# A change to a kernel

A Trainium2 kernel in raw Bass. Each change is traced through the code before it is run; then its result is given, and at the end why.

## The inputs

From the reference program:

~~~python
D_MODEL = 2048
BATCH = 1
SEQ = 256
DEPTH = 1
CHUNK = 64
Q_BLOCK = 128
MIX_WIDTH = D_MODEL
MLA_HEADS = 8
MLA_Q_RANK = 512
MLA_KV_RANK = 256
MLA_NOPE_DIM = 128
MLA_ROPE_DIM = 64
MLA_V_DIM = 128
FOX_HEADS = 8
FOX_HEAD_DIM = 128
D_FF = 5632
MACARON_WEIGHT = 0.5
ROPE_THETA = 10000.0
EPS = 1e-6
N_MOD = 9
FOX_WIDTH = FOX_HEADS * FOX_HEAD_DIM
IN_SIZES = (MLA_Q_RANK, MLA_KV_RANK, MLA_ROPE_DIM, FOX_WIDTH, FOX_WIDTH, FOX_WIDTH, FOX_HEADS)
IN_WIDTH = sum(IN_SIZES)
IN_OFFSETS = tuple(int(v) for v in np.cumsum(IN_SIZES)[:-1])
kernel_name = "hybrid_mla_fox_macaron_adaln_block"
_drawn_inputs = setup_inputs
def setup_inputs(seed: int = 0) -> dict:
    key = jax.random.key(seed)
    ks = jax.random.split(key, 32)
    f32 = jnp.float32
    L, D = DEPTH, D_MODEL
    def w(k, shape, fan_in, mult=1.0):
        return jax.random.normal(k, shape, f32) * (mult * fan_in ** -0.5)
    def gain(k, dim):
        return 1.0 + 0.05 * jax.random.normal(k, (L, dim), f32)
    return {
        "x": jax.random.normal(ks[0], (BATCH, SEQ, D), f32),
        "c": jax.random.normal(ks[1], (BATCH, D), f32),
        "w_ada": w(ks[2], (L, D, N_MOD * D), D, 0.5),
        "b_ada": 0.02 * jax.random.normal(ks[3], (L, N_MOD * D), f32),
        "g_ffn1_pre": gain(ks[4], D),
        "g_ffn1_post": gain(ks[5], D),
        "w1_gate": w(ks[6], (L, D, D_FF), D),
        "w1_up": w(ks[7], (L, D, D_FF), D),
        "w1_down": w(ks[8], (L, D_FF, D), D_FF),
        "g_mix_pre": gain(ks[9], D),
        "g_mix_post": gain(ks[10], D),
        "w_in": w(ks[11], (L, D, IN_WIDTH), D),
        "b_forget": jax.random.uniform(ks[12], (L, FOX_HEADS), f32, 1.0, 4.0),
        "g_q_a": gain(ks[13], MLA_Q_RANK),
        "w_uq": w(ks[14], (L, MLA_Q_RANK, MLA_HEADS * (MLA_NOPE_DIM + MLA_ROPE_DIM)), MLA_Q_RANK),
        "g_kv_a": gain(ks[15], MLA_KV_RANK),
        "w_ukv": w(ks[16], (L, MLA_KV_RANK, MLA_HEADS * (MLA_NOPE_DIM + MLA_V_DIM)), MLA_KV_RANK),
        "w_o": w(ks[17], (L, MIX_WIDTH, D), MIX_WIDTH),
        "g_ffn2_pre": gain(ks[18], D),
        "g_ffn2_post": gain(ks[19], D),
        "w2_gate": w(ks[20], (L, D, D_FF), D),
        "w2_up": w(ks[21], (L, D, D_FF), D),
        "w2_down": w(ks[22], (L, D_FF, D), D_FF),
    }
def setup_inputs(seed=0):
    import zlib
    import numpy as np
    out = dict(_drawn_inputs(seed))
    spreads = {}
    factors = {'g_ffn1_pre': 5.306,
     'g_ffn1_post': 6.992,
     'g_mix_pre': 3.447,
     'g_mix_post': 3.882,
     'g_q_a': 8.0,
     'g_kv_a': 6.447,
     'g_ffn2_pre': 5.647,
     'g_ffn2_post': 8.0}
    for name, (base, spread) in spreads.items():
        noise = np.random.default_rng([zlib.crc32(name.encode()), seed]).standard_normal(out[name].shape)
        drawn = base * np.exp(spread * noise) if base else spread * noise
        out[name] = __import__('jax').numpy.asarray(drawn.astype(out[name].dtype))
    for name, factor in factors.items():
        out[name] = (out[name] * factor).astype(out[name].dtype)
    return out
~~~

## The kernel

This version passes the check below. Parts that the changes do not touch are left out, as marked.

~~~python
from contextlib import ExitStack
import numpy as np
import concourse.bass as bass
from concourse import mybir
F32 = mybir.dt.float32
F32R = mybir.dt.float32r
BF16 = mybir.dt.bfloat16
ALU = mybir.AluOpType
ACT = mybir.ActivationFunctionType
AX_X = mybir.AxisListType.X
P = 128
SEQ = 256
TT = SEQ // P
D = 2048
KD = D // P
FF = 5632
Q_RANK, KV_RANK = 512, 256
NOPE, ROPE, DV = 128, 64, 128
# ... lines 19 to 21 left out
N_MOD = 9
IN_WIDTH = Q_RANK + KV_RANK + ROPE + 3 * HEADS * P + HEADS
NB = 512
# ... lines 25 to 42 left out
OPEN = 8
# ... lines 44 to 55 left out
class Block:
# ... lines 57 to 68 left out
    def half(self, u):
        return divmod(self.a + u, KD)
def make_plan():
# ... lines 72 to 93 left out
    tp, owner = {}, []
    def fills(name, n, by):
        tp[name] = len(owner)
        owner.extend((by * n)[:n])
    for f in ("1", "2"):
# ... lines 99 to 102 left out
        if f == "1":
            fills("modmix", 4, "va")
# ... lines 105 to 110 left out
    taken = [(o, owner[:n + 1].count(o)) for n, o in enumerate(owner)]
    return pl, tp, taken, order
def build(nc, A, const, out):
    pl, tp, taken, order = make_plan()
    ctx = ExitStack()
    with ctx:
        def sb(name, shape, dt=F32):
            return ctx.enter_context(nc.sbuf_tensor(name, shape, dt))
        def sem(name):
            return ctx.enter_context(nc.semaphore(name))
        mod = sb("mod", [P, N_MOD * KD])
        a_col = sb("a_col", [P, KD])
# ... lines 123 to 127 left out
        with nc.sbuf_tensor("raw", [P, RING, 2, NB], F32) as raw:
# ... lines 129 to 135 left out
        tmp = sb("tmp", [P, 2, NB])
        h_hi = sb("h_hi", [P, KD, SEQ], F32R)
        h_lo = sb("h_lo", [P, KD, SEQ], F32R)
        with ExitStack() as mix:
            def mx(name, shape, dt=F32):
                return mix.enter_context(nc.sbuf_tensor(name, shape, dt))
            qa_hi = mx("qa_hi", [P, Q_RANK // P, SEQ], F32R)
            qa_lo = mx("qa_lo", [P, Q_RANK // P, SEQ], F32R)
            ka_hi = mx("ka_hi", [P, KV_RANK // P, SEQ], F32R)
            ka_lo = mx("ka_lo", [P, KV_RANK // P, SEQ], F32R)
            fqk = mx("fqk", [P, 2 * HEADS, SEQ])
            fv = mx("fv", [P, TT, HEADS * P])
            v_mla = mx("v_mla", [P, TT, HEADS * DV])
            qnT = mx("qnT", [P, HEADS, SEQ])
            knT = mx("knT", [P, HEADS, SEQ])
            qrT = mx("qrT", [P, HEADS // 2, SEQ])
            krT = mx("krT", [P, 2, SEQ])
# ... lines 153 to 156 left out
            cumT = mx("cumT", [P, SEQ], BF16)
        chunk = SEQ
        with ExitStack() as start:
            start_acc = start.enter_context(nc.sbuf_tensor("start_acc", [P, 2, 2, NB], F32))
            start.enter_context(nc.sbuf_tensor("start_gap", [P, 8 * chunk], F32))
# ... lines 162 to 164 left out
        hid_hi = sb("hid_hi", [P, FF // P, SEQ], F32R)
        hid_lo = sb("hid_lo", [P, FF // P, SEQ], F32R)
# ... lines 167 to 192 left out
        tps = ctx.enter_context(nc.psum_tensor("tps", [P, 2, NB], F32))
# ... lines 194 to 205 left out
        t_full = sem("t_full")
        t_taken = {"v": sem("t_taken_v"), "a": sem("t_taken_a")}
        t_hi = sem("t_hi")
        h_ready = sem("h_ready")
# ... lines 210 to 224 left out
        chunk_scaled = sem("chunk_scaled")
        chunk_hi = sem("chunk_hi")
        chunk_lo = sem("chunk_lo")
        c_ready = sem("c_ready")
        gain_ready = sem("gain_ready")
# ... lines 230 to 260 left out
        XN = {"ffn1": 0, "mix": DB, "ffn2": 2 * DB}
        HR = {"ffn1": 0, "mix": 8, "qa": 16, "kv": 18, "ffn2": 19}
        TH = {}
        n_th = 0
        for k, n in (("mod1", 8), ("hid1", 2 * FB), ("modmix", 8), ("qa", 2), ("kv", 1), ("mod2", 8), ("hid2", 2 * FB)):
            TH[k] = n_th
            n_th += n
        XB = D // 2
        GATE = {"ffn1": 0, "mix": 1, "ffn2": 2}
        N_ATT = 2 * HEADS
        RUNS = {"gu1": [(b, 1) for b in range(OPEN_FF, FB)], "gu2": [(b, 1) for b in range(1, 5)] + [(5, FB - 5)]}
        def start_weight(w):
            for b in pl["pre"] + pl["gu1"]:
                if w < b.w_end:
# ... lines 275 to 281 stand in the diff
            if cp in (4, 5):
                return pair[(FIRST[name].g + 1) % 2][:, cp - 4, :]
            return tps[:, fill_of(name, cp) % 2, :]
        def fill_of(name, cp):
            return tp[name] + (cp if cp < 2 or name == "mod1" else cp - 4)
        def piece_full(name, cp):
            if 2 <= cp < 6:
                return turned, TURNED[name] + cp - 1
            return t_full, fill_of(name, cp) + 1
        def piece_scaled(name, cp):
            who = "va"[cp % 2]
            if 2 <= cp < 6:
                return scaled[who], TURNED[name] // 2 + cp // 2
            return t_taken[who], taken[fill_of(name, cp)][1]
# ... lines 296 to 301 left out
        def _(sp):
# ... lines 303 to 312 left out
            def stream(b, unit, i=0, per=0, per_w=0):
                for n, (kind, u) in enumerate(b.seq):
# ... lines 315 to 317 left out
                    else:
                        half, j = b.half(u)
                        load(b.r + n, ada[:, j, 2 * half:2 * half + 2, :])
# ... lines 321 to 327 left out
            def start_unit(w):
                turn, at, half = w // (2 * OPEN), w // 2 % OPEN, w % 2
                v = A["w1_up" if at % 2 else "w1_gate"].rearrange("(k p) n -> p k n", p=P)
                k, c0 = 4 * turn + 2 * half, at // 2 * NB
# ... lines 332 to 354 left out
            for f, gu, down in (("1", "gu1", "down1"), ("2", "gu2", "down2")):
# ... lines 356 to 360 left out
                for start, count in RUNS[gu]:
                    b = pl[gu][start]
                    if count == 1:
                        stream(b, gate_up(wg, wu, start))
                        continue
# ... lines 366 to 414 left out
        def _(act):
            def hi_unit(b, u, i=0, per=0, per_w=0, n=NB):
# ... lines 417 to 420 left out
                if b is pl["win"][1]:
                    act.wait_ge(forget_w_landed, 16)
                    nc.scalar.activation(w_hi[:, w % HI_RING, :, n:n + HEADS], forget[:, 2 * u:2 * u + 2, :], ACT.Copy)
                nc.scalar.activation(w_hi[:, w % HI_RING, :, 0:n], raw[:, r % RING, :, 0:n], ACT.Copy).then_inc(hi_ready, 1)
            def square_x(k, n):
# ... lines 426 to 431 left out
                nc.scalar.activation((tmp if n % 2 else s)[:, :, :].rearrange("p a b -> p (a b)"), x[:, t, c],
# ... lines 433 to 435 left out
            def normalise(k, tiles=(1,)):
                act.wait_ge(ref_ready, k + 1)
                for h in range(DB):
                    c = slice(h * NB, (h + 1) * NB)
                    for t in tiles:
                        nc.scalar.activation(y[:, t, c], x[:, t, c], ACT.Copy,
                                             scale=rstd[:, t:t + 1]).then_inc(xn_ready_a if t else xn_ready, 1)
            def root(k, width=D, t=slice(0, TT)):
                act.wait_ge(ms_ready, k + 1)
                nc.scalar.activation(rstd[:, t], total[:, t], ACT.Abs_reciprocal_sqrt, bias=eps[:],
                                     scale=1.0 / width).then_inc(rstd_ready, 1)
            def hi_piece(cp, dst):
                nc.scalar.activation(dst[:, 2 * cp:2 * cp + 2, :],
                                     tmp[:, cp % 2, :].rearrange("p (c t) -> p c t", c=2),
                                     ACT.Copy).then_inc(t_hi, 1)
            def hi_mod(name, cp, dst):
                act.wait_ge(t_taken["v"], taken[tp[name] + cp][1])
# ... lines 453 to 459 left out
            def act_piece(cp, name, h0, v):
                if cp % 2:
                    if cp > 1:
                        act.wait_ge(h_ready, h0 + cp - 1)
                    act.wait_ge(*piece_full(name, cp))
                    for c in range(2):
                        k, half = 2 * cp + c, slice(c * SEQ, (c + 1) * SEQ)
                        ins = nc.scalar.activation(tmp[:, cp % 2, half], piece_bank(name, cp)[:, half], ACT.Identity,
                                                   bias=mod[:, v * KD + k:v * KD + k + 1], scale=a_col[:, k:k + 1])
                    ins.then_inc(piece_scaled(name, cp)[0], 1)
                if cp == 0:
                    act.wait_ge(chunk_scaled, CHUNK0[name])
                    nc.scalar.activation(h_hi[:, 0, :], tmp[:, 0, 0:SEQ], ACT.Copy).then_inc(chunk_hi, 1)
                    act.wait_ge(*piece_scaled(name, cp))
                    nc.scalar.activation(h_hi[:, 1, :], tmp[:, 0, SEQ:], ACT.Copy).then_inc(t_hi, 1)
                    return
                act.wait_ge(*piece_scaled(name, cp))
                hi_piece(cp, h_hi)
            def modulate_piece(cp, h0, v):
                t0 = tp["mod1"]
                if cp > 1:
                    act.wait_ge(h_ready, h0 + cp - 1)
                act.wait_ge(t_full, t0 + cp + 1)
                act.wait_ge(gain_ready, cp // 2 + 1)
                for c in range(2):
                    k, half = 2 * cp + c, slice(c * SEQ, (c + 1) * SEQ)
                    ins = nc.scalar.activation(tmp[:, cp % 2, half], tps[:, (t0 + cp) % 2, half], ACT.Identity,
                                               bias=mod[:, v * KD + k:v * KD + k + 1], scale=a_col[:, k:k + 1])
                ins.then_inc(t_taken["a"], 1)
                act.wait_ge(t_taken["a"], taken[t0 + cp][1])
                hi_piece(cp, h_hi)
            def silu(b, i=0, per_w=0, per_g=0, t_prev=None, per_t=0, w=8):
                act.wait_ge(w_used, plus(b.w + w, i, per_w))
                if t_prev is not None:
                    act.wait_ge(t_full, plus(t_prev, i, per_t))
# ... lines 495 to 497 left out
            def hi_hid(t0, c0, i=0, per_t=0):
                for k in range(2):
                    act.wait_ge(t_full, plus(t0 + k + 1, i, per_t))
                    nc.scalar.activation(hid_hi[:, bass.ds(c0 + 2 * k, 2), :],
                                         tps[:, (t0 + k) % 2, :].rearrange("p (c t) -> p c t", c=2),
                                         ACT.Copy).then_inc(t_hi, 1)
            def gate_row(dst, t0, j0, n):
                for j in range(n):
                    act.wait_ge(t_full, t0 + j + 1)
                    nc.scalar.activation(dst[:, (j0 + j) * NB:(j0 + j + 1) * NB], tps[:, (t0 + j) % 2, :],
                                         ACT.Copy).then_inc(t_taken["a"], 1)
# ... lines 509 to 514 left out
            def branch_end(b, k_y, half, k_x=None, following=None):
                warm_root()
                for t in range(TT):
                    if t == 0:
                        act.wait_ge(half_used, half)
# ... lines 520 to 543 left out
            act.dma_start(fz[:, 0, 0, :], A["b_forget"].rearrange("(o h) -> o h", o=1).to_broadcast([P, HEADS])).then_inc(forget_landed, 16)
            act.wait_ge(c_landed, 16)
            nc.scalar.activation(c_col[:, 1, :], c_col[:, 0, :], ACT.Silu).then_inc(c_ready, 1)
            for n in range(4):
                square_x(N_X0, n)
            root(N_X0)
            act.wait_ge(cols_full, 1)
            normalise(N_X0, (0, 1))
            def start_hi(w):
                b, u = start_weight(w)
                hi_unit(b, u)
            def put_back(v):
                act.drain()
                for t in range(TT):
# ... lines 558 to 564 stand in the diff
            start_hi(3)
            for v in range(4 * OPEN):
                turn, at = v // OPEN, v % OPEN
                if v < 4 * OPEN - 2:
                    start_hi(2 * v + 4)
                    start_hi(2 * v + 5)
                if turn < 3:
                    act.wait_ge(w_used, 2 * v + 2)
                    for t in range(TT):
                        ins = nc.scalar.activation(partial(v)[:, t, :], pair[v % 2][:, t, :], ACT.Copy)
                    ins.then_inc(evac[v % 2], 1)
                elif at % 2 == 0:
                    t0 = tp["hid1"] + at
                    if at:
# ... lines 579 to 584 left out
                if turn < 3 and at == OPEN - 2:
                    for cp in (2 * turn + 2, 2 * turn + 3):
                        modulate_piece(cp, HR["ffn1"], 0)
            for f, gu, down in (("1", "gu1", "down1"), ("2", "gu2", "down2")):
                first = pl[gu][0]
                if f == "2":
                    normalise(N_XM)
                    modulate("mod2", HR["ffn2"], 6, first)
# ... lines 593 to 611 left out
                for n, b in enumerate(pl[down]):
                    for u in range(22):
                        if n == 0 and u < 2:
                            continue
# ... lines 616 to 624 left out
                modulate("modmix", HR["mix"], 3, win[0])
                def stage(b, dst, scale=1.0):
                    act.wait_ge(w_used, b.w_end)
                    for t in range(TT):
                        ins = nc.scalar.activation(dst(t), pair[b.g % 2][:, t, :], ACT.Copy, scale=scale)
# ... lines 630 to 638 left out
                for n in range(1, 8):
                    for u in range(8):
# ... lines 641 to 644 left out
                        if (n, u) == (4, 2):
                            act.wait_ge(fz_v, 1)
                            nc.scalar.activation(fz[:, 3], fz[:, 2], ACT.Exp, scale=-1.0).then_inc(fz_a, 1)
# ... lines 648 to 650 left out
                        if (n, u) == (6, 1):
                            act.wait_ge(sel_landed, 16 * 4)
                            nc.scalar.activation(sel_b[:], sel[:], ACT.Copy, scale=-FOX_SCALE).then_inc(sel_ready, 1)
# ... lines 654 to 684 left out
                for n in range(1, N_ATT + 6):
                    m = n - 6
                    if m >= 0:
                        act.wait_ge(o_full, m + 1)
                        nc.scalar.activation(h_hi[:, (m + HEADS) % N_ATT, :], mps[:, m % 2, 0:SEQ],
                                             ACT.Copy).then_inc(ohi_ready, 1)
                    m = n - 1
                    if m < N_ATT:
# ... lines 693 to 696 left out
                        if m >= 4:
                            act.wait_ge(t_full, tp["pt"] + m - 3)
                        for t in range(TT):
                            k0, k1 = (0, P) if t == 0 else (P, 3 * P)
                            ins = nc.scalar.activation(prob[:, m % 4, k0:k1], bank[:, k0:k1], ACT.Exp,
                                                       bias=nbias[:, m % 2, t:t + 1], scale=-1.0,
# ... lines 703 to 705 left out
                    if 0 <= m < N_ATT:
                        act.wait_ge(t_full, tp["pt"] + m + 1)
                        if m >= 2:
                            act.wait_ge(o_full, m - 1)
                        nc.scalar.activation(probT[:, m % 2, :], tps[:, (tp["pt"] + m) % 2, 0:3 * P],
                                             ACT.Copy).then_inc(t_taken["a"], 1)
# ... lines 712 to 715 left out
                for n, b in enumerate(wo):
                    for u in range(8):
                        if n == 0 and u < 5:
                            continue
# ... lines 720 to 724 left out
        def _(dve):
            def lo_unit(b, u, i=0, per=0, per_w=0, n=NB):
                r, w = b.r_of(u), b.w + u
                dve.wait_ge(hi_ready, plus(w + 1, i, per_w))
                if b is pl["win"][1]:
                    nc.vector.tensor_tensor(w_lo[:, r % RING, :, n:n + HEADS], forget[:, 2 * u:2 * u + 2, :],
                                            w_hi[:, w % HI_RING, :, n:n + HEADS], ALU.subtract)
                nc.vector.tensor_tensor(w_lo[:, r % RING, :, 0:n], raw[:, r % RING, :, 0:n],
                                        w_hi[:, w % HI_RING, :, 0:n], ALU.subtract).then_inc(raw_used, 1)
            def ada_unit(b, n, a):
                r, (half, j) = b.r + n, b.half(a)
                dve.wait_ge(raw_landed[r % RING], landed(r))
                into = acc[:, 0:2, :]
                if j == 0:
                    if not any(2 * half == first for first, _, _ in GROUPS):
# ... lines 740 to 750 left out
            def row_sums(q):
# ... lines 752 to 756 left out
                nc.vector.tensor_reduce(part_sum[:, at:at + 4 * DB], acc[:, 2, :].rearrange("p (b j) -> p b j", j=32),
                                        AX_X, ALU.add).then_inc(part_ready, 1)
# ... lines 759 to 781 left out
            def mod_columns(g):
# ... lines 783 to 785 left out
                nc.vector.tensor_tensor(mod[:, c], mps[:, 0, 0:DB * (end - first)], col[:, c], ALU.add).then_inc(mod_ready, 1)
            def power(k, width, columns, t=slice(0, TT)):
# ... lines 788 to 792 left out
                if columns > 1:
                    nc.vector.tensor_reduce(total[:, t], ssq[:, t, 0:columns], AX_X, ALU.add).then_inc(ms_ready, 1)
# ... lines 795 to 797 left out
                nc.vector.tensor_scalar(ms[:, t], total[:, t], 1.0 / width, EPS, ALU.mult, ALU.add)
                dve.drain()
            def refine(k, t=slice(0, TT)):
                dve.wait_ge(rstd_ready, k + 1)
                r, v, m = rstd[:, t], newton[:, t], ms[:, t]
                nc.vector.scalar_tensor_tensor(v, r, -0.5, r, ALU.mult, ALU.mult)
                dve.drain()
                nc.vector.tensor_tensor(v, v, m, ALU.mult)
                dve.drain()
                nc.vector.scalar_tensor_tensor(r, v, 1.5, r, ALU.add, ALU.mult).then_inc(ref_ready, 1)
                dve.drain()
            def normalise_tile0(h):
                c = slice(h * NB, (h + 1) * NB)
                nc.vector.tensor_scalar(y[:, 0, c], x[:, 0, c], rstd[:, 0:1], None, ALU.mult).then_inc(xn_ready, 1)
            def lo_piece(th, cp, dst_hi, dst_lo):
                dve.wait_ge(t_hi, TH[th] + cp + 1)
                nc.vector.tensor_tensor(dst_lo[:, 2 * cp:2 * cp + 2, :],
                                        tmp[:, cp % 2, :].rearrange("p (c t) -> p c t", c=2),
                                        dst_hi[:, 2 * cp:2 * cp + 2, :], ALU.subtract).then_inc(h_ready, 1)
            def scale_piece(t0, cp, gain, shift):
                dve.drain()
                dve.wait_ge(t_full, t0 + cp + 1)
                for c in range(2):
                    k, half = 2 * cp + c, slice(c * SEQ, (c + 1) * SEQ)
                    out, bank = tmp[:, cp % 2, half], tps[:, (t0 + cp) % 2, half]
                    if shift is None:
                        ins = nc.vector.tensor_scalar(out, bank, gain[:, k:k + 1], None, ALU.mult)
                    else:
                        ins = nc.vector.tensor_scalar(out, bank, gain[:, k:k + 1], shift[:, k:k + 1],
                                                      ALU.mult, ALU.add)
                ins.then_inc(t_taken["v"], 1)
            def modulate(name, shift, b):
                def scale(cp):
                    dve.drain()
                    dve.wait_ge(*piece_full(name, cp))
                    for c in range(2):
                        k, half = 2 * cp + c, slice(c * SEQ, (c + 1) * SEQ)
                        ins = nc.vector.tensor_scalar(tmp[:, cp % 2, half], piece_bank(name, cp)[:, half],
                                                      a_col[:, k:k + 1], shift[:, k:k + 1], ALU.mult, ALU.add)
                        if k == 0:
                            ins.then_inc(chunk_scaled, 1)
                    ins.then_inc(piece_scaled(name, cp)[0], 1)
                def lo(cp):
                    lo_piece(name, cp, h_hi, h_lo)
                def lo_first():
                    dve.wait_ge(chunk_hi, CHUNK0[name])
                    nc.vector.tensor_tensor(h_lo[:, 0, :], tmp[:, 0, 0:SEQ], h_hi[:, 0, :], ALU.subtract).then_inc(chunk_lo, 1)
                    dve.wait_ge(t_hi, TH[name] + 1)
                    nc.vector.tensor_tensor(h_lo[:, 1, :], tmp[:, 0, SEQ:], h_hi[:, 1, :], ALU.subtract).then_inc(h_ready, 1)
# ... lines 847 to 850 left out
                scale(0)
                lo_first()
                normalise_tile0(DB - 1)
                scale(2)
# ... lines 855 to 858 left out
                scale(4)
# ... lines 860 to 862 left out
                scale(6)
# ... lines 864 to 869 left out
            def gain_columns(v, pre):
                nc.vector.scalar_tensor_tensor(a_col[:], mod[:, (v + 1) * KD:(v + 2) * KD], 1.0,
                                               col[:, pre:pre + KD], ALU.add, ALU.mult)
                dve.drain()
                return mod[:, v * KD:(v + 1) * KD]
            def gate_columns(v, post, weight):
                nc.vector.scalar_tensor_tensor(g_col[:], mod[:, v * KD:(v + 1) * KD], weight,
                                               col[:, post:post + KD], ALU.mult, ALU.mult).then_inc(gate_ready, 1)
            def hidden(b, i=0, per_w=0, per_g=0):
# ... lines 879 to 881 left out
                for t in range(TT):
                    ins = nc.vector.tensor_tensor(s[:, t, :], s[:, t, :], pair[g % 2][:, t, :], ALU.mult)
                ins.then_inc(evac[g % 2], 1)
            def lo_hid(t0, th0, c0, i=0, per_t=0):
                for k in range(2):
                    dve.wait_ge(t_hi, plus(th0 + k + 1, i, per_t))
                    nc.vector.tensor_tensor(hid_lo[:, bass.ds(c0 + 2 * k, 2), :],
                                            tps[:, (t0 + k) % 2, :].rearrange("p (c t) -> p c t", c=2),
                                            hid_hi[:, bass.ds(c0 + 2 * k, 2), :],
                                            ALU.subtract).then_inc(t_taken["v"], 1)
            def evac_y(b, k, blk, gate, gate_fill, tiles=range(TT)):
                dve.wait_ge(t_taken["a"], taken[gate_fill][1])
                c = slice(blk * NB, (blk + 1) * NB)
                for t in tiles:
                    dve.wait_ge(sq_ready, SQ[k] + 2 * blk + t + 1)
                    ins = nc.vector.tensor_tensor(y[:, t, c], pair[b.g % 2][:, t, :], gate[:, c], ALU.mult)
                if t == TT - 1:
                    ins.then_inc(evac[b.g % 2], 1)
            def branch_end(b, k, gate, gate_fill, following=None):
                dve.wait_ge(t_taken["a"], taken[gate_fill][1])
                last = slice((DB - 1) * NB, DB * NB)
                for t in range(TT):
                    of_t = slice(t, t + 1)
                    power(k + t, D, DB, of_t)
                    ins = nc.vector.tensor_tensor(y[:, t, last], pair[b.g % 2][:, t, :], gate[:, last], ALU.mult)
# ... lines 907 to 910 left out
                    for h in range(D // width):
                        c = slice(h * width, (h + 1) * width)
                        nc.vector.scalar_tensor_tensor(x[:, t, c], y[:, t, c], rstd[:, of_t], x[:, t, c],
                                                       ALU.mult, ALU.add).then_inc(x_ready, 1)
                    if following is not None:
                        lo_unit(following, t)
            pre = pl["pre"][0]
# ... lines 918 to 921 left out
            def small_tiles():
                dve.wait_ge(small_landed, SMALL)
                nc.vector.tensor_copy(msk[:, 0, :], ident)
                for q in range(DB):
                    nc.vector.tensor_reduce(gather[:, q, 32 * q:32 * q + 32], ident.rearrange("p (g i) -> p i g", i=32), AX_X, ALU.add)
                nc.vector.tensor_scalar(msk[:, 1:3, :], y[:, 0, 2 * P:4 * P].rearrange("p (m q) -> p m q", m=2),
                                        -1.0, None, ALU.mult)
# ... lines 929 to 931 left out
            for n in range(KD):
                if n in BY_PE:
                    continue
# ... lines 935 to 941 left out
            def quarter_columns(e):
                dve.wait_ge(start_sum, e + 1)
                k = slice(DB * e, DB * (e + 1))
                of = lambda v: v[:, 0:2 * KD].rearrange("p (v k) -> p v k", v=2)[:, :, k]
                if e == 0:
                    sums = mps[:, 0, :].rearrange("p (v k n) -> p v k n", v=2, k=DB)[:, :, :, 0]
                else:
                    sums = ada_sum[:, :].rearrange("p (v k) -> p v k", v=2)
                    for v in range(2):
                        nc.vector.tensor_reduce(ada_sum[:, v * DB:(v + 1) * DB],
                                                mps[:, v, :].rearrange("p (c k) -> p c k", c=DB), AX_X, ALU.add)
                    dve.drain()
                nc.vector.tensor_tensor(of(mod), sums, of(col), ALU.add)
                dve.drain()
                nc.vector.scalar_tensor_tensor(a_col[:, k], mod[:, KD:2 * KD][:, k], 1.0,
# ... lines 957 to 963 stand in the diff
                    continue
# ... lines 965 to 976 stand in the diff
            lo_piece("mod1", 7, h_hi, h_lo)
            for n, b in enumerate(pl["gu1"][:OPEN_FF]):
                run(b, {3: lambda: hidden(pl["gu1"][n - 1])} if n else None, start=0 if n else 1)
                if n:
                    lo_hid(tp["hid1"] + 2 * (n - 1), TH["hid1"] + 2 * (n - 1), 4 * (n - 1))
            for f, gu, down in (("1", "gu1", "down1"), ("2", "gu2", "down2")):
                first, th = pl[gu][0], TH["hid" + f]
                pre_v = 0 if f == "1" else 6
                if f == "2":
                    power(N_XM, D, 2)
                    refine(N_XM)
                    modulate("mod2", shift, first)
                for start, count in RUNS[gu]:
                    before, b, at = pl[gu][start - 1], pl[gu][start], 2 * (start - 1)
# ... lines 991 to 1001 left out
                lo_unit(b0, 0)
                lo_unit(b0, 1)
# ... lines 1004 to 1018 left out
                shift = gain_columns(3, G_PRE["mix"])
# ... lines 1020 to 1023 left out
                modulate("modmix", shift, win[0])
                def take_qa():
                    b = win[0]
                    refine(N_QA)
                    for t in range(TT):
                        ins = nc.vector.tensor_scalar(y[:, t, 0:Q_RANK], pair[b.g % 2][:, t, :], rstd[:, t:t + 1],
                                                      None, ALU.mult)
                    ins.then_inc(evac[b.g % 2], 1)
                def take_kv():
# ... lines 1033 to 1036 left out
                    nc.vector.tensor_tensor(fz[:, 1], bank[:, :, KV_RANK + ROPE:KV_RANK + ROPE + HEADS],
                                            fz[:, 0, 0:1, :].to_broadcast([P, TT, HEADS]), ALU.add)
                    refine(N_KV)
                    for t in range(TT):
                        ins = nc.vector.tensor_scalar(y[:, t, Q_RANK:Q_RANK + KV_RANK], bank[:, t, 0:KV_RANK],
                                                      rstd[:, t:t + 1], None, ALU.mult)
                    ins.then_inc(evac[b.g % 2], 1)
                    dve.drain()
                    nc.vector.scalar_tensor_tensor(fz[:, 2], fz[:, 1], -1.0, fz[:, 1], ALU.mult,
                                                   ALU.max).then_inc(fz_v, 1)
                def rotate(x1, x2, o1, o2, cos, sin, shape):
                    dve.drain()
                    size = shape[1] * shape[2]
                    part = [tmp[:, k // 2, (k % 2) * size:(k % 2 + 1) * size].rearrange("p (a b) -> p a b", a=shape[1])
                            for k in range(4)]
                    for k, (u, v) in enumerate(((x1, cos), (x2, sin), (x1, sin), (x2, cos))):
                        nc.vector.tensor_tensor(part[k], u, v, ALU.mult)
                    dve.drain()
                    nc.vector.tensor_tensor(o1, part[0], part[1], ALU.subtract)
                    return nc.vector.tensor_tensor(o2, part[2], part[3], ALU.add)
                half = ROPE // 2
                cos = cst[:, C_COS:C_COS + TT * half].rearrange("p (t e) -> p t e", t=TT)
                sin = cst[:, C_SIN:C_SIN + TT * half].rearrange("p (t e) -> p t e", t=TT)
                def copy_fill(n, dst, rows=P, width=2):
                    dve.wait_ge(t_full, n + 1)
                    src = tps[0:rows, n % 2, 0:width * SEQ]
                    if width > 1:
                        src = src.rearrange("p (c t) -> p c t", c=width)
                    nc.vector.tensor_copy(dst, src).then_inc(t_taken["v"], 1)
                def before_unit(n, u):
                    if u == 2 and n == 4:
                        dve.wait_ge(t_full, tp["kpe"] + 1)
                        for k, rows in enumerate((slice(0, ROPE), slice(ROPE, P))):
                            ins = nc.vector.tensor_copy(krT[rows, k, :], tps[rows, tp["kpe"] % 2, 0:SEQ])
                        ins.then_inc(t_taken["v"], 1)
# ... lines 1072 to 1078 left out
                    if (n, u) == (2, 4):
                        lo_piece("qa", 0, qa_hi, qa_lo)
# ... lines 1081 to 1083 left out
                    if (n, u) == (2, 6):
                        lo_piece("qa", 1, qa_hi, qa_lo)
# ... lines 1086 to 1089 left out
                    if (n, u) == (3, 4):
                        lo_piece("kv", 0, ka_hi, ka_lo)
                    if (n, u) == (3, 5):
                        rotate(kpe[:, 0, :, 0:half], kpe[:, 0, :, half:ROPE], kpe[:, 1, :, 0:half], kpe[:, 1, :, half:ROPE],
                               cos, sin, [P, TT, half])
# ... lines 1095 to 1101 left out
                    if (n, u) == (4, 5):
                        dve.wait_ge(fz_a, 1)
                        nc.vector.tensor_scalar(fz[:, 3], fz[:, 3], 1.0, None, ALU.add).then_inc(fz_v, 1)
                    if (n, u) == (5, 4):
                        dve.wait_ge(fz_a, 2)
                        for part in range(3):
                            ins = nc.vector.scalar_tensor_tensor(lf[:, :, part * 32:part * 32 + HEADS], fz[:, 1], 0.0,
                                                                 fz[:, 4], ALU.min, ALU.subtract)
                        ins.then_inc(fz_v, 1)
                    if (n, u) == (6, 3):
                        dve.wait_ge(cum_full, 1)
                        whole, left = tmp[:, 0, 0:SEQ], tmp[:, 0, SEQ:2 * SEQ]
                        nc.vector.tensor_copy(whole, mps[:, 1, 0:SEQ])
# ... lines 1115 to 1117 left out
                        nc.vector.tensor_tensor(left, whole, cumT[:], ALU.subtract)
# ... lines 1119 to 1122 left out
                        nc.vector.tensor_tensor(cumT[64:96, :], left[64:96, :], cumT[64:96, :],
                                                ALU.subtract).then_inc(cum_ready, 1)
# ... lines 1125 to 1127 left out
                lo_unit(uq[0], 0)
                lo_unit(uq[0], 1)
                for b in uq[1:]:
                    lo_unit(b, 0)
                    lo_unit(b, 1)
                def rotate_q(t):
                    q = q_rope[:, t, :].rearrange("p (h e) -> p h e", h=HEADS)
                    q1, q2 = q[:, :, 0:half], q[:, :, half:ROPE]
                    c, d = (v[:, t:t + 1, :].to_broadcast([P, HEADS, half]) for v in (cos, sin))
                    rotate(q1, q2, q1, q2, c, d, [P, HEADS, half]).then_inc(rot_ready, 1)
                lo_unit(ukv[0], 0)
                lo_unit(ukv[1], 0)
                dve.wait_ge(evac[uq[0].g % 2], uq[0].g // 2 + 1)
                rotate_q(0)
                lo_unit(ukv[2], 0)
                rotate_q(1)
                lo_unit(ukv[3], 0)
                for k in range(2):
                    copy_fill(tp["qr"] + k, qrT[:, 2 * k:2 * k + 2, :])
                for n in range(N_ATT + 6):
# ... lines 1148 to 1157 left out
                    if 0 <= m < N_ATT:
# ... lines 1159 to 1161 left out
                        for t in range(TT):
                            k0, k1 = (0, P) if t == 0 else (P, 3 * P)
                            ins = nc.vector.tensor_scalar(prob[:, m % 4, k0:k1], prob[:, m % 4, k0:k1],
                                                          rinv[:, m % 2, t:t + 1], None, ALU.mult)
                        ins.then_inc(prob_ready, 1)
                    if n == N_ATT + 2:
                        gate_columns(5, G_POST["mix"], 1.0)
                    m = n - 6
                    if 0 <= m < N_ATT:
                        o = (m + HEADS) % N_ATT
                        dve.wait_ge(ohi_ready, m + 1)
                        nc.vector.tensor_tensor(h_lo[:, o, :], mps[:, m % 2, 0:SEQ], h_hi[:, o, :],
                                                ALU.subtract).then_inc(o_ready, 1)
# ... lines 1175 to 1185 left out
                shift = gain_columns(6, G_PRE["ffn2"])
                branch_end(wo[-1], N_YM, gate_mix, tp["gatemix"] + DB - 1, pl["gu2"][0])
        @block.tensor
        def _(pe):
# ... lines 1190 to 1205 left out
            def first_unit(b, name):
                w, r = b.w, b.r
                pe.wait_ge(raw_used, r + 1)
                for kk in range(2):
                    wh, wl = w_hi[:, w % HI_RING, kk, :], w_lo[:, r % RING, kk, :]
                    o = [pair[b.g % 2][:, t, :] for t in range(TT)]
                    hi = [h_hi[:, kk, t * P:(t + 1) * P] for t in range(TT)]
                    lo = [h_lo[:, kk, t * P:(t + 1) * P] for t in range(TT)]
                    if kk == 0:
                        pe.wait_ge(chunk_hi, CHUNK0[name])
                    else:
                        pe.wait_ge(t_hi, TH[name] + 1)
                    for t in range(TT):
                        nc.tensor.matmul(o[t], hi[t], wh, start=kk == 0, stop=False)
                        nc.tensor.matmul(o[t], hi[t], wl, start=False, stop=False)
# ... lines 1221 to 1227 stand in the diff
            def turned_unit(b, u, rhs_hi, rhs_lo, k0, g, first, last):
                w, r = b.w + u, b.r_of(u)
                pe.wait_ge(raw_used, r + 1)
                for kk in range(2):
                    hi, lo = rhs_hi[:, k0 + kk, :], rhs_lo[:, k0 + kk, :]
                    for c in range(NB // P):
                        o = pair[g % 2][:, c // 2, c % 2 * SEQ:(c % 2 + 1) * SEQ]
                        at = slice(c * P, (c + 1) * P)
                        wh, wl = w_hi[:, w % HI_RING, kk, at], w_lo[:, r % RING, kk, at]
                        nc.tensor.matmul(o, wh, hi, start=first and kk == 0 and c % 2 == 0, stop=False,
                                         skip_group_check=True)
                        nc.tensor.matmul(o, wh, lo, start=False, stop=False, skip_group_check=True)
                        ins = nc.tensor.matmul(o, wl, hi, start=False, stop=last and kk == 1, skip_group_check=True)
                ins.then_inc(w_used, 1)
# ... lines 1242 to 1254 left out
            def fill_free(n):
                if n >= 2:
                    who, count = taken[n - 2]
                    pe.wait_ge(t_taken[who], count)
            def transposes(n, parts, free=True):
                if free:
                    fill_free(n)
                for k, src in enumerate(parts):
                    rows = src.shape[1]
                    ins = nc.tensor.transpose(tps[0:rows, n % 2, k * P:(k + 1) * P], src, ident)
                ins.then_inc(t_full, 1)
# ... lines 1266 to 1270 left out
            def turn_ahead(name, k, u, m):
                for cp in ((0, 1, 2, 3), (4, 5), (6, 7))[u] if u < 3 else ():
                    if not 2 <= cp < 6:
                        turn_x(fill_of(name, cp) - cp, k, cp)
                        continue
# ... lines 1276 to 1297 left out
            def start_columns(e):
# ... lines 1299 to 1302 left out
                pe.wait_ge(gain_ready, e)
# ... lines 1304 to 1327 left out
            def gate_up(b, i=0, per=0, per_w=0, per_g=0, ready=None, after=None, ahead=None):
                for u in range(16):
# ... lines 1330 to 1334 left out
                    if ready is not None and u == 0:
                        first_unit(b, "mod2")
                        continue
                    if ready is not None and u < 8:
                        pe.wait_ge(h_ready, ready + u + 1)
                    unit(b, u, h_hi, h_lo, 2 * (u % 8), g, u % 8 == 0, u % 8 == 7, i, per, per_w)
# ... lines 1341 to 1349 left out
            pe.wait_ge(setup, 1)
            start_turn(7)
            start_turn(10)
            turn_x(tp["mod1"], XN["ffn1"], 0)
            turn_x(tp["mod1"], XN["ffn1"], 1)
            start_turn(13)
            keep_warm(6)
            start_columns(0)
            keep_warm(16)
            for v in range(4 * OPEN):
                turn, at = v // OPEN, v % OPEN
                if turn == 0:
                    bank_free(v)
                else:
# ... lines 1364 to 1369 stand in the diff
                if turn < 3 and at == 1:
                    for cp in (2 * turn + 2, 2 * turn + 3):
                        turn_x(tp["mod1"], XN["ffn1"], cp)
                if turn < 3 and at == OPEN - 2:
                    start_columns(turn + 1)
                if turn == 3 and at % 2 == 0 and at:
                    pe.wait_ge(evac[1], v // 2)
                    turn_s(tp["hid1"] + at - 2)
            for f, gu, down in (("1", "gu1", "down1"), ("2", "gu2", "down2")):
                first, t0 = pl[gu][0], tp["hid" + f]
                by_v = sum(who == "v" for who, _ in taken[:t0])
                if f == "2":
                    pe.wait_ge(mod_ready, 4)
                    keep_warm(66)
                    gate_up(first, ready=HR["ffn2"], ahead=lambda u: turn_ahead("mod2", XN["ffn2"], u, 4))
                pe.wait_ge(t_taken["a"], taken[t0 - 1][1])
                for start, count in RUNS[gu]:
                    before, b, at = pl[gu][start - 1], pl[gu][start], 2 * (start - 1)
                    with pe.Fori(0, count) as i:
                        def turn_last():
                            pe.wait_ge(evac[(before.g + 1) % 2], (before.g + 1) // 2 + 1 + i)
                            pe.wait_ge(t_taken["v"], by_v + at + i * 2)
# ... lines 1392 to 1399 left out
                who, count = taken[tp["hidlast" + f] + 1]
                for n, b in enumerate(pl[down]):
                    bank_free(b.g)
                    for u in range(18 if n == DB - 1 else 22):
                        if n == 0 and u == 20:
                            pe.wait_ge(t_taken[who], count)
# ... lines 1406 to 1415 left out
                for n, b in enumerate(win):
                    bank_free(b.g)
                    for u in range(8):
                        if n == 0:
                            turn_ahead("modmix", XN["mix"], u, 3)
                            if u == 0:
                                first_unit(b, "modmix")
                                continue
                            pe.wait_ge(h_ready, HR["mix"] + u + 1)
                        if 2 <= n <= 5:
                            turned_unit(b, u, h_hi, h_lo, 2 * u, b.g, u == 0, u == 7)
                        else:
                            unit(b, u, h_hi, h_lo, 2 * u, b.g, u == 0, u == 7,
                                 n=KV_RANK + ROPE + HEADS if n == 1 else NB)
                        if n and u == (7 if n <= 3 else 5):
# ... lines 1431 to 1443 left out
                            if n == 5:
                                pe.wait_ge(fz_v, 3)
                                nc.tensor.matmul(mps[:, 1, 0:P], lf[:, 0, :], tri, start=True, stop=True)
                                nc.tensor.matmul(mps[:, 1, P:SEQ], lf[:, 0, :], ones, start=True, stop=False)
                                nc.tensor.matmul(mps[:, 1, P:SEQ], lf[:, 1, :], tri, start=False,
                                                 stop=True).then_inc(cum_full, 1)
                uq, ukv, wo = pl["uq"], pl["ukv"], pl["wo"]
                pe.wait_ge(h_ready, HR["kv"] + 1)
# ... lines 1452 to 1494 left out
                def outputs(m):
                    pe.wait_ge(t_taken["a"], taken[tp["pt"] + m][1])
# ... lines 1497 to 1506 left out
                    nc.tensor.matmul(o[:, P:SEQ], v[0], pt[:, P:2 * P], start=True, stop=False)
                    nc.tensor.matmul(o[:, P:SEQ], v[1], pt[:, 2 * P:3 * P], start=False, stop=True).then_inc(o_full, 1)
# ... lines 1509 to 1511 left out
                def wo_unit(b, u):
                    unit(b, u, h_hi, h_lo, rows_of_wo(u), b.g, u == 0, u == 7)
                for n in range(N_ATT + 5):
                    if n < N_ATT:
                        if n == 2:
                            pe.wait_ge(evac[ukv[3].g % 2], ukv[3].g // 2 + 1)
                        if n == HEADS:
                            who, count = taken[tp["qr"] + 1]
                            pe.wait_ge(t_taken[who], count)
# ... lines 1521 to 1532 left out
                gate_rows("mix", tp["gatemix"])
                for n, b in enumerate(wo):
# ... lines 1535 to 1540 left out
                    if n == DB - 1:
                        skewed_units(b, h_hi, h_lo, rows_of_wo)
# ... lines 1543 to 1546 left out
def constants():
# ... lines 1548 to 1555 left out
    half = ROPE // 2
# ... lines 1557 to 1591 left out
~~~

## The check

Each version is built for the chip and then run in the instruction-level simulator with its race detector on. The run must end, and the outputs must be finite and agree with the reference within bounds. A version can fail by a data race, a semaphore race, a deadlock, NaN or inf, wrong values, a read of memory that it has not written, or a refusal by the build. The simulator fills memory that was never written with NaN and refuses most reads of bytes that still belong to an earlier tile.

## Change 1, to the kernel above

~~~diff
--- before.py
+++ after.py
@@ -275,7 +275,8 @@
                     return b, w - b.w
         FIRST = {"modmix": pl["win"][0], "mod2": pl["gu2"][0]}
         TURNED = {"modmix": 0, "mod2": 4}
-        CHUNK0 = {"modmix": 1, "mod2": 2}
+        CHUNK0 = {"mod1": 1, "modmix": 2, "mod2": 3}
+        ROWS = {"mod1": HR["ffn1"], "modmix": HR["mix"], "mod2": HR["ffn2"]}
         def piece_bank(name, cp):
             if cp in (2, 3):
                 return mps[:, cp - 2, :]
@@ -558,7 +559,14 @@
                     ins = nc.scalar.activation(pair[v % 2][:, t, :], partial(v)[:, t, :], ACT.Copy)
                 ins.then_inc(restored, 1)
             start_hi(0)
-            modulate_piece(0, HR["ffn1"], 0)
+            act.wait_ge(t_full, tp["mod1"] + 1)
+            act.wait_ge(gain_ready, 1)
+            nc.scalar.activation(tmp[:, 0, 0:SEQ], tps[:, tp["mod1"] % 2, 0:SEQ], ACT.Identity,
+                                 bias=mod[:, 0:1], scale=a_col[:, 0:1]).then_inc(chunk_scaled, 1)
+            act.wait_ge(chunk_scaled, CHUNK0["mod1"])
+            nc.scalar.activation(h_hi[:, 0, :], tmp[:, 0, 0:SEQ], ACT.Copy).then_inc(chunk_hi, 1)
+            act.wait_ge(t_taken["a"], taken[tp["mod1"]][1])
+            nc.scalar.activation(h_hi[:, 1, :], tmp[:, 0, SEQ:], ACT.Copy).then_inc(t_hi, 1)
             start_hi(1)
             modulate_piece(1, HR["ffn1"], 0)
             start_hi(2)
@@ -957,7 +965,15 @@
                                                col[:, G_PRE["ffn1"]:G_PRE["ffn1"] + KD][:, k],
                                                ALU.add, ALU.mult).then_inc(gain_ready, 1)
                 dve.drain()
+            lo_unit(pre, 0)
             quarter_columns(0)
+            dve.wait_ge(t_full, tp["mod1"] + 1)
+            nc.vector.tensor_scalar(tmp[:, 0, SEQ:], tps[:, tp["mod1"] % 2, SEQ:2 * SEQ], a_col[:, 1:2], mod[:, 1:2],
+                                    ALU.mult, ALU.add).then_inc(t_taken["a"], 1)
+            dve.wait_ge(chunk_hi, CHUNK0["mod1"])
+            nc.vector.tensor_tensor(h_lo[:, 0, :], tmp[:, 0, 0:SEQ], h_hi[:, 0, :], ALU.subtract).then_inc(chunk_lo, 1)
+            dve.wait_ge(t_hi, TH["mod1"] + 1)
+            nc.vector.tensor_tensor(h_lo[:, 1, :], tmp[:, 0, SEQ:], h_hi[:, 1, :], ALU.subtract).then_inc(h_ready, 1)
             for kind, n in woven(WOVEN):
                 if kind == "A":
                     start_ada(KD + n)
@@ -965,12 +981,13 @@
                 turn, place = divmod(n, 2 * OPEN)
                 if place == 1 and turn:
                     quarter_columns(turn)
-                lo_unit(pre, n)
+                if n:
+                    lo_unit(pre, n)
                 if place == 1 and turn:
                     lo_piece("mod1", 2 * turn, h_hi, h_lo)
                     lo_piece("mod1", 2 * turn + 1, h_hi, h_lo)
-                if turn == 0 and place < 2:
-                    lo_piece("mod1", place, h_hi, h_lo)
+                if n == 1:
+                    lo_piece("mod1", 1, h_hi, h_lo)
             quarter_columns(3)
             run(pl["gu1"][0], stop=1)
             lo_piece("mod1", 6, h_hi, h_lo)
@@ -1221,7 +1238,7 @@
                     if kk == 0:
                         pe.wait_ge(chunk_lo, CHUNK0[name])
                     else:
-                        pe.wait_ge(h_ready, HR[name[3:] if name == "modmix" else "ffn2"] + 1)
+                        pe.wait_ge(h_ready, ROWS[name] + 1)
                     for t in range(TT):
                         ins = nc.tensor.matmul(o[t], lo[t], wh, start=False, stop=False)
                 ins.then_inc(w_used, 1)
@@ -1364,6 +1381,9 @@
                     pe.wait_ge(restored, v - OPEN + 1)
                 for half in range(2):
                     b, u = start_weight(2 * v + half)
+                    if v == 0 and half == 0:
+                        first_unit(b, "mod1")
+                        continue
                     if at == 0:
                         pe.wait_ge(h_ready, HR["ffn1"] + 2 * turn + half + 1)
                     unit(b, u, h_hi, h_lo, 4 * turn + 2 * half, v, turn == 0 and half == 0, half == 1, added=turn > 0)
~~~

### Trace

1. The hunks, in order.
- Hunk 1: `CHUNK0` gains "mod1": 1 and shifts "modmix" to 2 and "mod2" to 3. New table `ROWS` maps names to `HR` values 0, 8, 19.
- Hunk 2 (ScalarE): `modulate_piece(0, ...)` is replaced. ScalarE now scales only columns 0:256 of `tps[:, tp["mod1"] % 2]` into `tmp[:, 0, 0:SEQ]`, increments `chunk_scaled`, `chunk_hi` and `t_hi`, and no longer increments `t_taken["a"]` for piece 0.
- Hunk 3 (VectorE): `lo_unit(pre, 0)` moves ahead of `quarter_columns(0)`. VectorE scales columns 256:512 of the same `tps` slot into `tmp[:, 0, SEQ:]`, increments `t_taken["a"]`, then writes `h_lo[:, 0]` (`chunk_lo`) and `h_lo[:, 1]` (`h_ready`).
- Hunk 4 (VectorE): the woven loop skips `lo_unit(pre, 0)` and `lo_piece("mod1", 0, ...)`.
- Hunk 5 (TensorE): the `h_ready` wait in `first_unit` uses `ROWS[name] + 1`.
- Hunk 6 (TensorE): the unit at v = 0, half = 0 becomes `first_unit(b, "mod1")`.

2. Counts of the chunk semaphores. `chunk_scaled`: one new increment from ScalarE at the start, then one per VectorE `scale(0)` at `k == 0` for modmix and mod2, giving 1, 2, 3. `chunk_hi`: the new ScalarE copy, then `act_piece` with cp = 0 twice, giving 1, 2, 3. `chunk_lo`: the new subtract, then `lo_first` twice. All three match `CHUNK0` = 1, 2, 3.

3. `ROWS` against the old expression. For "modmix", `name[3:]` is "mix" and `HR["mix"]` = 8; `ROWS["modmix"]` = 8. For "mod2" the old value was `HR["ffn2"]` = 19; `ROWS["mod2"]` = 19. For "mod1" the wait is `h_ready` ≥ 1, met by the new `h_lo[:, 1]` subtract. Totals of `t_hi` and `h_ready` are unchanged: the removed `hi_piece(0)` and `lo_piece("mod1", 0)` each gave one increment, and each is replaced by exactly one.

4. The PSUM slot. `tps` is `[P, 2, NB]` fp32: each slot holds 512 × 4 B = 2048 B per partition. The Trainium skill, "PSUM — Partial Sum Buffer", gives a bank as 2 KiB per partition. A slot is therefore one bank's worth of bytes. `transposes` fills it with one matmul output per 128 columns, and the matmuls into `pair[..][:, t, :]` write 512 columns, the same slot shape. Slot `tp["mod1"] % 2` holds chunk k = 0 in bytes 0 to 1023 and chunk k = 1 in bytes 1024 to 2047, on all 128 partitions, so all four quadrants.

5. Who reads that slot now. ScalarE: `act.wait_ge(t_full, tp["mod1"] + 1)`, `act.wait_ge(gain_ready, 1)`, then the activation reads `tps[:, tp["mod1"] % 2, 0:SEQ]`. VectorE: `quarter_columns(0)` ends with `.then_inc(gain_ready, 1)` and `dve.drain()`, then `dve.wait_ge(t_full, tp["mod1"] + 1)`, then the `tensor_scalar` reads `tps[:, tp["mod1"] % 2, SEQ:2 * SEQ]`. Is either read ordered after the other? ScalarE's read waits on `gain_ready`, which VectorE raises before its own read, so nothing ties ScalarE to the end of VectorE's read. VectorE's read has no wait on `chunk_scaled` or `chunk_hi`; `dve.wait_ge(chunk_hi, ...)` comes after it. Both engines are released by the same two events, `t_full` and `gain_ready` = 1, and start nearly together. The Trainium skill, "PSUM — Partial Sum Buffer", states that two engines on one bank and quadrant at once raise `PSUM_COLLISION`, a ScalarE read against a VectorE read included, and also at disjoint columns. Before the change both halves were read by ScalarE alone, in `modulate_piece`. The change leaves two unordered reads of one bank by two engines: a bank conflict.

6. The release of the slot. `fill_free(n)` waits on `t_taken[who]` for fill n − 2. At v = 1 (`turn < 3 and at == 1`) TensorE calls `turn_x(tp["mod1"], ..., 2)`, whose body is left out, and fill `tp["mod1"] + 2` lands in the same slot. `t_taken["a"]` is now raised by VectorE's read alone. Does TensorE overwrite while ScalarE still reads columns 0:256? TensorE passes `first_unit` at v = 0 first, with `pe.wait_ge(chunk_hi, 1)`. ScalarE raises `chunk_hi` after `act.wait_ge(chunk_scaled, 1)`, which fires on completion of its PSUM read. That chain closes the overwrite.

7. Two writers of `t_taken["a"]`. VectorE gives count c = `taken[tp["mod1"]][1]`; ScalarE gives c + 1 in `modulate_piece(1)`. Can ScalarE's increment meet the wait for c? ScalarE executes `act.wait_ge(t_taken["a"], c)` before it issues `modulate_piece(1)`, so only VectorE's increment can meet it. The later wait for c + 1 needs both. No ambiguity arises here.

8. SBUF hand-offs in `tmp[:, 0]`. The `h_hi[:, 0]` copy follows `chunk_scaled`. The `h_hi[:, 1]` copy reads `tmp[:, 0, SEQ:]` after `t_taken["a"]`. VectorE's first subtract follows `chunk_hi`, its second follows `t_hi` ≥ `TH["mod1"] + 1` = 1, which is behind VectorE's own write through ScalarE's wait. Reuse by `modulate_piece(2)` waits `h_ready` ≥ 1; the `h_lo[:, 0]` subtract precedes that increment on the same queue, as in `lo_first`. An earlier use of `tmp` is `square_x` with odd n on ScalarE; the chain from there to VectorE's new write runs through `root`, `normalise` and the transposes behind `t_full`, part of which is left out. `a_col[:, 1:2]` and `mod[:, 1:2]` are written in `quarter_columns(0)`, each followed by `dve.drain()`; both pointer scalars are fp32, and the op has one PSUM tensor input, which is legal.

9. The moved `lo_unit(pre, 0)`. It waits `hi_ready` ≥ `pre.w` + 1, raised by `start_hi(0)`, which ScalarE issues before its `gain_ready` wait. ScalarE reaches it after `cols_full` and `normalise`. `quarter_columns(0)` waits `start_sum`, fed by `start_columns(0)`. No cycle shows in the printed lines; the waits inside `hi_unit` are left out. `raw_used` keeps its total, though its first increment moves earlier only past `quarter_columns(0)`, which raises none in the printed lines.

10. `first_unit` at v = 0. It writes `pair[b.g % 2]` and reads slot `b.r % RING`, where `unit` was given group v = 0 and `b.r_of(u)`. With u = 0 these agree if `pre.g` is even and `r_of(0)` is `b.r`; both definitions are left out. `start=kk == 0` reproduces the first flag, `stop=False` matches `half == 1` being false, and `w_used` gets one increment.

11. Weighing. Counts balance (steps 2, 3, 7), the overwrite and SBUF hand-offs close (steps 6, 8), and no deadlock shows (step 9). The fault in step 5 is present on every schedule as a missing order, and it occurs early, before `first_unit` issues a matmul, so ahead of any value error from step 10. The forecast is that the race detector reports the ScalarE and VectorE reads of one `tps` bank as a PSUM bank conflict.

Verdict before the run: it fails with a data race (chance of passing: 17 in 100).

### Result

The version failed with a data race.

~~~text
PsumBankConflict: PSUM bank conflict (core 0): DVE READ(tps) and the earlier Activation READ(tps) both use PSUM bank 4, partitions 0-31, and nothing orders them: the earlier instruction is Activation instruction #24 and engine DVE is only synchronized with Activation instructions through #23.
Prior Instruction I-1867 : ACT Activation wait:S[gain_ready]>=1 out=[dt.float32@tmp_set:[[1024, 128], [1, 256]]] in=[dt.float32@tps_set:[[1024, 128], [1, 256]], dt.float32@mod_set:[[144, 128], [1, 1]], dt.float32@a_col_set:[[16, 128], [1, 1]], 0] func=ActivationFunctionType.Identity  update:S[chunk_scaled]++1
Current Instruction I-4505 : DVE TensorScalarPtr wait:S[t_full]>=1 out=[dt.float32@tmp_set+256:[[1024, 128], [1, 256]]] in=[dt.float32@tps_set+256:[[1024, 128], [1, 256]], dt.float32@a_col_set+1:[[16, 128], [1, 1]], dt.float32@mod_set+1:[[144, 128], [1, 1]]] op0=AluOpType.mult reverse0=False op1=AluOpType.add reverse1=False apply_transpose=False is_tensor_scalar_addr=False is_scalar_tensor_tensor=False is_tensor_tensor_scan=False negate_second_output=False  update:S[t_taken_a]++1
~~~

## Trying a fix

Step 5 found this fault: the DVE READ(tps) of columns 256 to 511 is synchronized with Activation only through #23, while #24 reads bank 4. The repair must order I-4505 after I-1867; #24 already raises `chunk_scaled`, so a VectorE wait on it suffices.

~~~diff
--- before.py
+++ after.py
@@ -969,4 +969,5 @@
             quarter_columns(0)
             dve.wait_ge(t_full, tp["mod1"] + 1)
+            dve.wait_ge(chunk_scaled, CHUNK0["mod1"])
             nc.vector.tensor_scalar(tmp[:, 0, SEQ:], tps[:, tp["mod1"] % 2, SEQ:2 * SEQ], a_col[:, 1:2], mod[:, 1:2],
                                     ALU.mult, ALU.add).then_inc(t_taken["a"], 1)
~~~

The wait for `chunk_scaled` at 1 completes only after the ScalarE read, and its `t_taken["a"]` increment then covers both reads. ScalarE needs only `t_full` and `gain_ready` first, both raised without this wait, so no cycle arises. No count changes. The remaining risk is a hidden fault: `first_unit` uses `b.r` and `b.g`, and the moved `lo_unit(pre, 0)` relies on the left-out order of `raw_used`. Chance of passing: 82 in 100.

The patched version passed the check.

The run confirms that the wait on `chunk_scaled` orders the two reads; the patched version was not run on a chip. The patch cures the fault and gives up only the overlap of the two scalings. The split work and the early `first_unit` stay. The forecast's remaining risk rested on left-out lines (`b.r`, `b.g`, the order of `raw_used`), and the run shows no fault there.

## Why change 1 failed

The rule that decides the case is in the Trainium skill, "PSUM — Partial Sum Buffer": two engines must not access one bank and quadrant at once, two reads at disjoint columns included. Before the change, ScalarE alone read both halves in `modulate_piece`.

On a chip, where the reads overlap, that page has the run end with status 1004 and colliding readers mostly get wrong data (not run for this kernel).

The trace in hindsight. The forecast was right. Step 5 decided it: it named both reads, the missing wait and the bank rule. Step 4 rested on the left-out PSUM layout for bank alignment; the message confirms one bank. Steps 6, 8, 9 and 10 rested partly on left-out lines (`turn_x`, the `square_x` chain, `hi_unit`, the order that `woven(WOVEN)` gives, `pre.g` and `r_of`). The patched version keeps those places apart from the added wait, and in the simulator they raise no race, deadlock or wrong value. No run showed a second fault.

To carry over. When a change splits the evacuation of one PSUM slot between ScalarE and VectorE by columns, compute whether both halves lie in one 2 KiB bank and quadrant. If they do, one read must be ordered after the other's completion, for example by a wait on a semaphore which that completion raises or by a chain of waits that starts there; a shared wait on the producer does not order them.
